# A change to a kernel

A Trainium2 kernel in raw Bass. Each change is traced through the code before it is run; then its result is given, and at the end why.

## The inputs

From the reference program:

~~~python
D_MODEL = 2048
BATCH = 1
SEQ = 256
DEPTH = 1
D_MIX = D_MODEL
HEAD_DIM = 128
ATTN_WIDTH = D_MIX // 2
N_ATTN_HEADS = ATTN_WIDTH // HEAD_DIM
ROPE_DIM = HEAD_DIM // 4
ROPE_THETA = 500000.0
DILATED_PATTERNS = ((128, 1), (512, 4), (2048, 16))
ATTN_BLOCK = 128
RNN_WIDTH = D_MIX - ATTN_WIDTH
RNN_BLOCKS = 16
RNN_BLOCK_DIM = RNN_WIDTH // RNN_BLOCKS
CONV_WIDTH = 4
RGLRU_C = 8.0
PEER_HEADS = 8
PEER_NKEYS = 128
PEER_EXPERTS = PEER_NKEYS * PEER_NKEYS
PEER_TOPK = 16
PEER_KEY_DIM = 128
PEER_TOKEN_BLOCK = 128
PLE_DIM = 256
PROJ_IN = 3 * ATTN_WIDTH + 2 * RNN_WIDTH
EPS = 1e-6
kernel_name = "hybrid_dilated_attn_rglru_peer_block"
_drawn_inputs = setup_inputs
def setup_inputs(seed: int = 0) -> dict:
    key = jax.random.key(seed)
    ks = jax.random.split(key, 26)
    def nrm(k, shape, scale):
        return jax.random.normal(k, shape, jnp.float32) * scale
    def gain(k, shape):
        return 1.0 + 0.05 * jax.random.normal(k, shape, jnp.float32)
    a0 = jax.random.uniform(ks[11], (DEPTH, RNN_WIDTH), jnp.float32, 0.9, 0.999) ** (1.0 / RGLRU_C)
    return {
        "x": nrm(ks[0], (BATCH, SEQ, D_MODEL), 1.0),
        "p": nrm(ks[1], (DEPTH, BATCH, SEQ, PLE_DIM), 1.0),
        "positions": jnp.broadcast_to(jnp.arange(SEQ, dtype=jnp.int32), (BATCH, SEQ)),
        "mix_norm": gain(ks[2], (DEPTH, D_MODEL)),
        "w_in": nrm(ks[3], (DEPTH, D_MODEL, PROJ_IN), D_MODEL ** -0.5),
        "conv_w": nrm(ks[4], (DEPTH, CONV_WIDTH, RNN_WIDTH), CONV_WIDTH ** -0.5),
        "conv_b": nrm(ks[5], (DEPTH, RNN_WIDTH), 0.02),
        "rg_wa": nrm(ks[6], (DEPTH, RNN_BLOCKS, RNN_BLOCK_DIM, RNN_BLOCK_DIM), RNN_BLOCK_DIM ** -0.5),
        "rg_ba": nrm(ks[7], (DEPTH, RNN_WIDTH), 0.02),
        "rg_wx": nrm(ks[8], (DEPTH, RNN_BLOCKS, RNN_BLOCK_DIM, RNN_BLOCK_DIM), RNN_BLOCK_DIM ** -0.5),
        "rg_bx": nrm(ks[9], (DEPTH, RNN_WIDTH), 0.02),
        "rg_lambda": jnp.log(a0) - jnp.log1p(-a0),
        "attn_out_norm": gain(ks[12], (DEPTH, ATTN_WIDTH)),
        "rnn_out_norm": gain(ks[13], (DEPTH, RNN_WIDTH)),
        "w_out": nrm(ks[14], (DEPTH, D_MIX, D_MODEL), D_MIX ** -0.5),
        "ffn_norm": gain(ks[15], (DEPTH, D_MODEL)),
        "peer_wq": nrm(ks[16], (DEPTH, D_MODEL, PEER_HEADS * 2 * PEER_KEY_DIM), D_MODEL ** -0.5),
        "peer_subkeys": nrm(ks[17], (DEPTH, PEER_HEADS, 2, PEER_NKEYS, PEER_KEY_DIM), PEER_KEY_DIM ** -0.5),
        "peer_u": nrm(ks[18], (DEPTH, PEER_EXPERTS, D_MODEL), D_MODEL ** -0.5),
        "peer_v": nrm(ks[19], (DEPTH, PEER_EXPERTS, D_MODEL), 0.5),
        "ple_norm": gain(ks[20], (DEPTH, D_MODEL)),
        "ple_w_gate": nrm(ks[21], (DEPTH, D_MODEL, D_MODEL), D_MODEL ** -0.5),
        "ple_b_gate": nrm(ks[22], (DEPTH, D_MODEL), 0.02),
        "ple_proj": nrm(ks[23], (DEPTH, PLE_DIM, D_MODEL), PLE_DIM ** -0.5),
        "final_norm": gain(ks[24], (D_MODEL,)),
    }
def setup_inputs(seed=0):
    import zlib
    import numpy as np
    out = dict(_drawn_inputs(seed))
    spreads = {}
    factors = {'rg_ba': 6.969, 'rg_bx': 5.321, 'ple_norm': 8.0, 'ple_b_gate': 49.452}
    for name, (base, spread) in spreads.items():
        noise = np.random.default_rng([zlib.crc32(name.encode()), seed]).standard_normal(out[name].shape)
        drawn = base * np.exp(spread * noise) if base else spread * noise
        out[name] = __import__('jax').numpy.asarray(drawn.astype(out[name].dtype))
    for name, factor in factors.items():
        out[name] = (out[name] * factor).astype(out[name].dtype)
    return out
~~~

## The kernel

This version passes the check below. Parts that the changes do not touch are left out, as marked.

~~~python
from contextlib import ExitStack
import numpy as np
import concourse.bass as bass
from concourse import mybir
ALU = mybir.AluOpType
ACT = mybir.ActivationFunctionType
AX_X = mybir.AxisListType.X
F32 = mybir.dt.float32
BF16 = mybir.dt.bfloat16
F32R = mybir.dt.float32r
I32 = mybir.dt.int32
U32 = mybir.dt.uint32
P = 128
S = 256
TB = S // P
D = 2048
KC = D // P
HEADS = 8
A = HEADS * P
RC = 8
ROT = 16
SCALE = float(P) ** -0.5
EPS = 1e-6
TAPS = 4
RGLRU_C = 8.0
PH = 8
HC = 2 * PH
KEYS = 128
TOPK = 16
SLOTS = PH * TOPK
NEG = -3.0e38
MASKED = -1.0e30
UW = 1024
RAW = 8
CV = 4
GE = 8
NG = 128 // GE
AHEAD = 5
U_XR = 0
U_GATE = U_XR + 16
U_QKV = U_GATE + 16
U_OUTR = U_QKV + 48
U_OUTA = U_OUTR + 16
U_WQ = U_OUTA + 16
U_U0 = U_WQ + 32
U_VU = U_U0 + 16 * AHEAD
U_V1 = U_VU + 32 * (NG - AHEAD)
U_LAST = U_V1 + 16 * (AHEAD - 1)
U_PROJ = U_LAST + 16
U_PLE = U_PROJ + 4
UNITS = U_PLE + 32
M_OUTR, M_OUTA, M_V = 6, 10, 14
M_PROJ = M_V + 4 * NG
M_PLE = M_PROJ + 4
C_MIX, C_FFN, C_PLE = 0, 16, 32
C_GA, C_GR, C_CW, C_CB, C_BA, C_BX, C_LAM = 48, 56, 64, 96, 104, 112, 120
C_FREQ = 128
C_END = 144
BESIDE2 = (0, 1, 8, 9, 10)
TAU = 6.283185307179586
TAU1 = 6.28125
TAU2 = 0.0019350051879882812
TAU3 = 3.019915981956753e-07
ROUND = 12582912.0
def beside1(i):
    return i + sum(1 for e in BESIDE2 if e < i)
def build(nc, stream, x, x_t, positions, cols, masks, w_a, w_x, subkeys, p_t, b_gate, final_norm, iota, ident, g_dram, out):
    ctx = ExitStack()
    with ctx:
        def sb(name, shape, dt=F32):
            return ctx.enter_context(nc.sbuf_tensor(name, shape, dt))
        def sem(name):
            return ctx.enter_context(nc.semaphore(name))
        bank = [ctx.enter_context(nc.psum_tensor(f"bank{i}", [P, 512], F32)) for i in range(8)]
        xop = sb("xop", [P, KC, 2, S], F32R)
        with nc.sbuf_tensor("rtmp", [P, 2, D], F32) as rtmp:
            pass
        with nc.sbuf_tensor("rop", [P, GE, 2, S], F32R) as rop:
            pass
        with nc.sbuf_tensor("hot", [P, 2, 4, P, 8], BF16) as hot:
            pass
        wop = sb("wop", [P, GE, 2, S], F32R)
        pop = sb("pop", [P, 2, 2, S], F32R)
# ... lines 84 to 92 left out
        sml = sb("sml", [P, 512])
# ... lines 94 to 103 left out
        ar = arena
# ... lines 105 to 131 left out
        stg = [ar[:, 8192:10240], ar[:, 12288:14336]]
        gt = ar[:, 10240:12288]
        irep = ar[:, 10240:10752].bitcast(BF16).rearrange("p (i t) -> p i t", t=8)
        eqb = ar[:, 10752:11776].bitcast(BF16).rearrange("p (n i t) -> p n i t", n=2, t=8)
        fnb = ar[:, 8192:10240]
        pp = ar[:, 4096:8192].rearrange("p (b d) -> p b d", b=TB)
        bias = ar[:, 10240:12288]
        xg = ar[:, 0:4096].rearrange("p (k t) -> p k t", k=KC)
        junks = [ar[:, o:o + 4096].rearrange("p (n b d) -> p n b d", n=4, b=TB) for o in (8192, 0)]
        sg = ar[:, 12288:14336].rearrange("p (n b d) -> p n b d", n=2, b=TB)
        praw = ar[:, 10240:10752].rearrange("p (c t) -> p c t", c=2)
        ring = AHEAD * GE * S
        raw_in = [sem(f"raw_in{i}") for i in range(RAW)]
        hi_done, lo_done, unit_used = sem("hi_done"), sem("lo_done"), sem("unit_used")
        col_in, const_in, bd_in, sk_in, late_in = sem("col_in"), sem("const_in"), sem("bd_in"), sem("sk_in"), sem("late_in")
        xt_in = [sem(f"xt_in{i}") for i in range(4)]
        x_in = [sem(f"x_in{i}") for i in range(TB)]
        mask_in, diag_done, bc_ready, bc_copied = sem("mask_in"), sem("diag_done"), sem("bc_ready"), sem("bc_copied")
        xg_scaled, xg_high = sem("xg_scaled"), sem("xg_high")
        mm_free, st_free, ua_free = sem("mm_free"), sem("st_free"), sem("ua_free")
        ssq_done = sem("ssq_done")
        xt_ready, xt_gain, xt_split = sem("xt_ready"), sem("xt_gain"), sem("xt_split")
        dve_step = sem("dve_step")
        trig_ready, sin_done = sem("trig_ready"), sem("sin_done")
        rope_done = sem("rope_done")
# ... lines 157 to 175 left out
        N_CONST = 4
        block = ctx.enter_context(nc.Block())
        @block.sync
        def _(sp):
            def first(b):
                sp.dma_start(raw[:, b, :], stream[b]).then_inc(raw_in[b], 16)
            first(0)
            for b in range(4):
                sp.dma_start(xtr[:, 4 * b:4 * b + 4, :], x_t[:, 4 * b:4 * b + 4, :]).then_inc(xt_in[b], 16)
                if b == 1:
                    first(1)
            first(2)
            first(3)
            for b in range(TB):
                sp.dma_start(hres[:, b, :], x[P * b:P * b + P, :]).then_inc(x_in[b], 16)
                first(4 + b)
            first(6)
            first(7)
            with sp.Fori(1, UNITS // RAW) as i:
                for b in range(RAW):
                    sp.wait_ge(lo_done, RAW * i + b - RAW + 1)
                    sp.dma_start(raw[:, b, :], stream[RAW * i + b]).then_inc(raw_in[b], 16)
            for n in range(UNITS // RAW * RAW, UNITS):
                sp.wait_ge(lo_done, n - RAW + 1)
                sp.dma_start(raw[:, n % RAW, :], stream[n]).then_inc(raw_in[n % RAW], 16)
            for b in range(TB):
                for e in range(2):
                    sp.wait_ge(y_done, 2 * b + e + 1)
                    sp.dma_start(out[P * b:P * b + P, 1024 * e:1024 * e + 1024],
                                 xs[:, b, 1024 * e:1024 * e + 1024]).then_inc(out_done, 16)
            sp.wait_ge(out_done, 64)
        @block.gpsimd
        def _(pool):
            pool.memset(ones[:], 1.0).then_inc(one_done, 1)
            with pool.Fori(0, UNITS // CV // 2) as i:
                for b in range(2 * CV):
                    pool.wait_ge(hi_done, 2 * CV * i + b + 1)
                    pool.tensor_tensor(lo[:, b % CV, :], raw[:, b, :], hi[:, b % CV, :].bitcast(F32),
                                       ALU.subtract).then_inc(lo_done, 1)
            for n in range(UNITS // (2 * CV) * 2 * CV, UNITS):
                pool.wait_ge(hi_done, n + 1)
                pool.tensor_tensor(lo[:, n % CV, :], raw[:, n % RAW, :], hi[:, n % CV, :].bitcast(F32),
                                   ALU.subtract).then_inc(lo_done, 1)
        @block.scalar
        def _(act):
            made = [0]
            def round_unit(n, k, loop):
                act.wait_ge(raw_in[k], 2 * (n - k) + 16)
                if loop or n >= CV:
                    act.wait_ge(unit_used, n - CV + 1)
                act.activation(hi[:, k % CV, :], raw[:, k, :], ACT.Copy).then_inc(hi_done, 1)
            def round_to(n):
                while made[0] <= min(n, UNITS - 1):
                    round_unit(made[0], made[0] % RAW, False)
                    made[0] += 1
# ... lines 231 to 235 left out
            def root(n, at_):
                act.wait_ge(mean_done, n + 1)
                act.activation(at_, at_, ACT.Sqrt).then_inc(root_done, 1)
            def squares(n, m, c):
                act.wait_ge(mm_free, m + 1)
                for b in range(TB):
                    ins = act.activation(junks[n - 1][:, c, b, :], hres[:, b, 512 * c:512 * c + 512], ACT.Square,
                                         accum_out=sml[:, 32 + 4 * b + c:33 + 4 * b + c])
                ins.then_inc(ssq_done, 1)
            def gains(n, c0, ks, src):
                for k in ks:
                    if k % 2 == 0 and n:
                        act.wait_ge(xt_ready, 8 * (n - 1) + k // 2 + 1)
                    if k % 2 == 0 and n != 1 and k >= 4:
                        act.wait_ge(xt_split, 8 * n + k // 2 - 1)
                    act.activation(xg[:, k, :] if n == 1 else tmp[:, k // 2 % 2, k % 2, :], src(k), ACT.Copy,
                                   scale=col[:, c0 + k:c0 + k + 1]).then_inc(xt_gain, 1)
            def turned(k):
                return bank[4 + k // 2 % 4][:, k % 2 * S:k % 2 * S + S]
# ... lines 255 to 289 left out
            def beside(m, u):
                if (m, u) == (0, 1):
                    root(1, naive)
                if (m, u) == (0, 4):
                    act.wait_ge(trig_ready, 1)
                    act.activation(sml[:, 128:192], sml[:, 64:128], ACT.Sin).then_inc(sin_done, 1)
                if (m, u) == (1, 0):
                    act.wait_ge(rm_done, 1)
                    act.dma_start(madd, masks[0]).then_inc(mask_in, 16)
                    act.dma_start(mcnt, masks[1]).then_inc(mask_in, 16)
                if m == 1 and u < 4:
                    for c in (2 * u, 2 * u + 1):
                        act.activation(ig[:, c, :], gate[:, c, :], ACT.Copy,
                                       scale=col[:, C_GR + c:C_GR + c + 1]).then_inc(rm_gain, 1)
                if m == 1 and 4 <= u < 6:
                    o = 1024 * (u - 4)
                    act.activation(rsq[:, o:o + 1024], ar[:, 12288 + o:13312 + o], ACT.Square).then_inc(rm_gain, 1)
                if (m, u) == (2, 4):
                    root(2, sml[:, 26:28])
# ... lines 309 to 317 left out
            for i in range(HEADS + 3):
# ... lines 319 to 334 left out
                if 0 <= h < HEADS:
                    act.wait_ge(pt_ready, h + 1)
                    if h >= 2:
                        act.wait_ge(pv_ready, h - 1)
                    act.activation(pt[:, h % 2, :], bank[6][:, 0:384], ACT.Copy).then_inc(pt_copied, 1)
                h = i - 3
                if 0 <= h < HEADS:
# ... lines 342 to 348 left out
            for c in range(4):
                for u in range(4):
# ... lines 351 to 355 left out
                    if c >= 1 and u == 2:
                        gains(1, C_FFN, range(4 * c - 4, 4 * c), turned)
            act.dma_start(ar[:, 4096:6144], subkeys).then_inc(sk_in, 16)
            squares(1, M_OUTA + 3, 3)
            gains(1, C_FFN, (12, 13), turned)
            root(4, sml[:, 10:12])
            gains(1, C_FFN, (14, 15), turned)
            round_to(U_WQ + CV - 1)
            for kk in range(KC // 2):
                act.wait_ge(xg_scaled, kk + 1)
                act.activation(xop[:, 2 * kk:2 * kk + 2, 0, :], xg[:, 2 * kk:2 * kk + 2, :], ACT.Copy).then_inc(xg_high, 1)
            for j in range(HC):
                round_to(U_WQ + 2 * j + 1 + CV - 1)
                act.wait_ge(unit_used, U_WQ + 2 * j + 2)
                if j >= 2:
                    act.wait_ge(key_ready, j - 1)
                act.activation(qt[:, j % 2, :], bank[j % 4][:, 0:S], ACT.Copy).then_inc(st_free, 1)
            def gelu_tile(g, j, n0):
                act.wait_ge(unit_used, n0 + 2 * j + 2)
                start = g % AHEAD * (GE * S) + j * S
                act.activation(ar[:, bass.ds(start, S)] if not isinstance(start, int) else ar[:, start:start + S],
                               bank[4 + j % 2][:, 0:S], ACT.Gelu_apprx_tanh).then_inc(ua_free, 1)
            def ahead(g, before=None):
                n0 = U_U0 + 2 * GE * g
                for j in range(GE):
                    for e in range(2):
                        off = 2 * j + e + CV - 1
                        round_unit(n0 + off, off % RAW, True)
                    if j == 0 and before is not None:
                        before()
                    gelu_tile(g, j, n0)
            act.wait_ge(key_ready, HC)
            ahead(0)
            act.wait_ge(bm_done, TB)
            act.activation(ex, ex, ACT.Exp).then_inc(eg_done, 1)
            ahead(1)
            def spread(g, j, first):
                n0, c = U_U0 + 2 * GE * g, GE * (g - 2) + j
                for e in range(2):
                    off = 2 * j + e + CV - 1
                    round_unit(n0 + off, off % RAW, True)
                gelu_tile(g, j, n0)
                b = j % 2
                for s in range(4):
                    act.wait_ge(g_ready, 4 * c + s + 1)
                    if s == 0 and not (first and j < 2):
                        act.wait_ge(g_out[b], 8 * (c - b))
                    act.activation(stg[b].rearrange("p (i t) -> p t i", t=16)[:, 4 * s:4 * s + 4, :],
                                   bank[s][:].rearrange("p (t i) -> p t i", t=4), ACT.Copy).then_inc(g_copied, 1)
                act.wait_ge(g_copied, 4 * c + 4)
                act.dma_start(g_dram[:, :, c * P:c * P + P].rearrange("g p x -> p g x") if isinstance(c, int)
                              else g_dram[:, :, bass.ds(c * P, P)].rearrange("g p x -> p g x"),
                              stg[b].rearrange("p (g x) -> p g x", g=NG)).then_inc(g_out[b], 16)
            for j in range(GE):
                spread(2, j, True)
            for j in range(GE):
                spread(3, j, False)
            def first_weights():
                act.wait_ge(g_out[0], 128)
                act.wait_ge(g_out[1], 128)
                act.dma_start(gt, g_dram[0]).then_inc(g_in, 16)
            ahead(AHEAD - 1, first_weights)
            def v_units(n0):
                for off in range(CV - 1, 16 + CV - 1):
                    round_unit(n0 + off, off % RAW, True)
            def next_weights(g):
                act.wait_ge(g_used, g)
                act.dma_start(gt, g_dram[bass.ds(g, 1)].rearrange("g p x -> p (g x)")).then_inc(g_in, 16)
            with act.Fori(0, NG - AHEAD) as g:
                next_weights(g + 1)
                n0 = U_VU + 32 * g
                v_units(n0)
                for j in range(GE):
                    for e in range(2):
                        off = 16 + 2 * j + e + CV - 1
                        round_unit(n0 + off, off % RAW, True)
                    gelu_tile(g + AHEAD, j, n0 + 16)
            with act.Fori(NG - AHEAD, NG - 1) as g:
                next_weights(g + 1)
                v_units(U_V1 + 16 * (g - (NG - AHEAD)))
            made[0] = U_LAST + CV - 1
            for c in range(4):
                for u in range(4):
                    round_to(U_LAST + 4 * c + u + CV - 1)
                    if c >= 1 and u == 1:
                        squares(2, M_PROJ - 4 + c - 1, c - 1)
                    if c >= 1 and u == 2:
                        gains(2, C_PLE, range(4 * c - 4, 4 * c), turned)
            act.wait_ge(wexp_done, 4 * NG)
            act.dma_start(fnb, final_norm).then_inc(late_in, 16)
            act.dma_start(bias, b_gate).then_inc(late_in, 16)
            squares(2, M_PROJ - 1, 3)
            for m in range(4):
                round_to(U_PROJ + m + CV - 1)
                act.wait_ge(unit_used, U_PROJ + m + 1)
                for b in range(TB):
                    ins = act.activation(pp[:, b, 512 * m:512 * m + 512], bank[m % 2 * 2 + b][:], ACT.Copy)
                ins.then_inc(mm_free, 1)
                if m == 1:
                    gains(2, C_PLE, range(12, KC), turned)
            root(5, sml[:, 12:14])
            def sigmoids(m):
                act.wait_ge(mm_free, M_PLE + m + 1)
                for b in range(TB):
                    act.activation(sg[:, m % 2, b], sg[:, m % 2, b], ACT.Sigmoid).then_inc(sig_done, 1)
            def last_squares(m):
                for b in range(TB):
                    act.wait_ge(ple_done, 2 * m + b + 1)
                    act.activation(xs[:, b, 512 * m:512 * m + 512], hres[:, b, 512 * m:512 * m + 512], ACT.Square,
                                   accum_out=sml[:, 32 + 4 * b + m:33 + 4 * b + m]).then_inc(ssq_done, 1)
            for m in range(4):
                for u in range(8):
                    round_to(U_PLE + 8 * m + u + CV - 1)
                    if m >= 1 and u == 1:
                        sigmoids(m - 1)
                    if m >= 1 and u == 3:
                        last_squares(m - 1)
            sigmoids(3)
            act.activation(sml[:, 500:501], ones[:, 0:1], ACT.Sqrt)
            last_squares(3)
            root(6, sml[:, 482:484])
        @block.tensor
        def _(pe):
            def wide(n, k, pair, x_of, first, last, loop=True):
                pe.wait_ge(lo_done, n + 1)
                for e in range(2):
                    xk = x_of(e)
                    for b in range(TB):
                        acc = bank[2 * pair + b][:]
                        wh, wl = hi[:, k, 512 * e:512 * e + 512], lo[:, k, 512 * e:512 * e + 512]
                        xh, xl = xk[:, 0, P * b:P * b + P], xk[:, 1, P * b:P * b + P]
                        pe.matmul(acc, xh, wh, start=first and e == 0, stop=False)
                        pe.matmul(acc, xh, wl, start=False, stop=False)
                        ins = pe.matmul(acc, xl, wh, start=False, stop=last and e == 1)
                ins.then_inc(unit_used, 1)
            def tall(n, k, acc, half, pairs=None):
                pe.wait_ge(lo_done, n + 1)
                for e in range(8):
                    if pairs is not None and e % 2 == 0:
                        pe.wait_ge(xt_split, pairs + 4 * half + e // 2 + 1)
                    xk = xop[:, 8 * half + e]
                    wh, wl = hi[:, k, P * e:P * e + P], lo[:, k, P * e:P * e + P]
                    pe.matmul(acc, wh, xk[:, 0, :], start=half == 0 and e == 0, stop=False)
                    pe.matmul(acc, wh, xk[:, 1, :], start=False, stop=False)
                    ins = pe.matmul(acc, wl, xk[:, 0, :], start=False, stop=half == 1 and e == 7)
                ins.then_inc(unit_used, 1)
            def chunk(m, n0, units, x_of, loop=False, pair=None, weights=None, beside=None):
                pair = m % 2 if pair is None else pair
                if loop or m >= 2:
                    pe.wait_ge(mm_free, m - 1)
                for u in range(units):
                    if weights is not None:
                        pe.wait_ge(wexp_done, weights + u + 1)
                    wide(n0 + u, ((n0 if isinstance(n0, int) else 0) + u) % CV, pair, lambda e, u=u: x_of(2 * u + e),
                         u == 0, u == units - 1)
                    if u == 1 and beside is not None:
                        beside()
            def turn(n, c):
                pe.wait_ge(mm_free, (M_V, M_PROJ)[n - 1] - 3 + c)
                for kk in (2 * c, 2 * c + 1):
                    if kk >= 4:
                        pe.wait_ge(xt_gain, 16 * n + 2 * kk - 6)
                    for e in range(2):
                        for b in range(TB):
                            k = 2 * kk + e
                            ins = pe.transpose(bank[4 + kk % 4][:, S * e + P * b:S * e + P * b + P],
                                               hres[:, b, P * k:P * k + P], idn[:])
                    ins.then_inc(xt_ready, 1)
            def broadcast(n):
                pe.wait_ge(diag_done, n + 1)
                if n:
                    pe.wait_ge(xt_gain, KC + 10)
                for b in range(TB):
                    ins = pe.matmul(bank[4][:, P * b:P * b + P], ones[:], grest[:, P * b:P * b + P], start=True, stop=True)
                ins.then_inc(bc_ready, 1)
            pe.wait_ge(one_done, 1)
            for j in range(2 * RC):
# ... lines 533 to 538 left out
                if j == RC + 1:
                    pe.wait_ge(bd_in, 64)
                    pe.wait_ge(conv_done, 1)
                    for n in range(2 * RC):
                        if n >= 4:
                            pe.wait_ge(gates_done, n - 3)
                        pe.matmul(bank[4 + n % 4][:, 0:S], bd[:, n // RC, n % RC, :], xc[:, n % RC, :],
                                  start=True, stop=True).then_inc(bd_ready, 1)
            pe.wait_ge(st_free, 16)
            chunk(0, U_QKV, 8, lambda k: xop[:, k])
# ... lines 549 to 558 left out
            def side_unit(n):
                m, u = n // 4, n % 4
                if u == 0:
                    pe.wait_ge(mm_free, M_OUTR + m - 1)
                wide(U_OUTR + n, n % CV, m % 2, lambda e: rop[:, 2 * u + e], u == 0, u == 3)
            pe.wait_ge(const_in, 16 * N_CONST)
            pe.wait_ge(rnn_split, 1)
            for i in range(HEADS + 3):
# ... lines 567 to 580 left out
                if 0 <= h < HEADS:
# ... lines 582 to 585 left out
                    pe.matmul(bank[5][:, 0:P], qh[:, 0:P], kh[:, 0:P], start=True, stop=True)
                    pe.matmul(bank[5][:, P:384], qh[:, P:S], kh, start=True, stop=True).then_inc(sc_ready, 1)
                h = i - 2
                if 0 <= h < HEADS:
# ... lines 590 to 596 left out
                if 0 <= h < HEADS:
                    pe.wait_ge(pt_copied, h + 1)
                    pe.wait_ge(mm_free, 6)
                    if h >= 1:
                        pe.wait_ge(pv_gain, h)
# ... lines 602 to 604 left out
                    pe.matmul(bank[7][:, P:S], v0, pr[:, P:S], start=True, stop=False)
                    pe.matmul(bank[7][:, P:S], v1, pr[:, S:384], start=False, stop=True).then_inc(pv_ready, 1)
                side_unit(beside1(i + 1) - 1)
            def attended(k):
                pe.wait_ge(at_split, k + 1)
                return xop[:, GE + k]
            chunk(M_OUTA, U_OUTA, 4, attended)
            pe.wait_ge(asum_ready, 1)
            for b in range(TB):
                ins = pe.matmul(bank[7][:, 256 + 2 * b:257 + 2 * b], sqsum[:, P * b:P * b + P], ones[:, 0:1],
                                start=True, stop=True)
            ins.then_inc(asum_out, 1)
            for c in range(1, 4):
                chunk(M_OUTA + c, U_OUTA + 4 * c, 4, lambda k: xop[:, GE + k], beside=lambda: turn(1, c - 1))
            turn(1, 3)
            broadcast(1)
            def key_scores(j):
                pe.wait_ge(st_free, 16 + j + 1)
                if j >= 2:
                    pe.wait_ge(key_read, j - 1)
                for b in range(TB):
                    ins = pe.matmul(bank[6 + j % 2][:, P * b:P * b + P], qt[:, j % 2, P * b:P * b + P],
                                    skey[:, j, :], start=True, stop=True)
                ins.then_inc(key_ready, 1)
            for j in range(HC):
                if j >= 4:
                    pe.wait_ge(st_free, 16 + j - 3)
                for u in range(2):
                    tall(U_WQ + 2 * j + u, (2 * j + u) % CV, bank[j % 4][:, 0:S], u, 8 if j == 0 else None)
                if j == 0:
                    pe.wait_ge(sk_in, 16)
                if j >= 2:
                    key_scores(j - 2)
            key_scores(HC - 2)
            key_scores(HC - 1)
            def expert_pair(n0, t, each=None):
                for b in range(2):
                    if not isinstance(t, int) or t + b >= 2:
                        pe.wait_ge(ua_free, t + b - 1)
                    for u in range(2):
                        tall(n0 + 2 * b + u, 2 * b + u, bank[4 + b][:, 0:S], u)
                    if each:
                        each(b)
            def spread(c, first):
                for s in range(4):
                    if s % 2 == 0:
                        pe.wait_ge(hot_done, 2 * c + s // 2 + 1)
                    if not first:
                        pe.wait_ge(g_copied, 4 * c + s - 3)
                    for k in range(4):
                        rows = hot[:, s // 2, :, :, 4 * (s % 2) + k]
                        for part in range(3):
                            ins = pe.matmul(bank[s][:, P * k:P * k + P], rows[:, 0], rows[:, 1 + part],
                                            start=part == 0, stop=part == 2)
                    ins.then_inc(g_ready, 1)
# ... lines 660 to 675 left out
            def values(g, n0):
                with pe.Fori(0, 2) as q:
                    for e in range(2):
                        chunk(M_V + 4 * g + 2 * q + e, n0 + 8 * q + 4 * e, 4, lambda k: wop[:, k], True, e,
                              weights=4 * g)
            with pe.Fori(0, NG - AHEAD) as g:
                values(g, U_VU + 32 * g)
                with pe.Fori(0, GE // 2) as q:
                    expert_pair(U_VU + 32 * g + 16 + 4 * q, GE * (g + AHEAD) + 2 * q)
            with pe.Fori(NG - AHEAD, NG - 1) as g:
                values(g, U_V1 + 16 * (g - (NG - AHEAD)))
            for c in range(4):
                chunk(M_PROJ - 4 + c, U_LAST + 4 * c, 4, lambda k: wop[:, k], weights=4 * (NG - 1),
                      beside=(lambda: turn(2, c - 1)) if c else None)
            for m in range(4):
                chunk(M_PROJ + m, U_PROJ + m, 1, lambda k: pop[:, k])
                if m == 1:
                    turn(2, 3)
            def gained(k):
                pe.wait_ge(xt_split, 16 + k // 2 + 1)
                return xop[:, k]
            for m in range(4):
                chunk(M_PLE + m, U_PLE + 8 * m, 8, gained)
        @block.vector
        def _(dve):
            steps, issued = [0], [0]
            def link(ins):
                steps[0] = steps[0] + 1
                issued[0] += 1
                ins.then_inc(dve_step, 1)
                dve.wait_ge(dve_step, steps[0])
            def ts(out_, in_, s1, s2, op0, op1=ALU.bypass):
                return dve.tensor_scalar(out_, in_, s1, s2, op0, op1)
            def tt(out_, a_, b_, op):
                return dve.tensor_tensor(out_, a_, b_, op)
            def stt(out_, a_, s_, b_, op0, op1, **kw):
                return dve.scalar_tensor_tensor(out_, a_, s_, b_, op0, op1, **kw)
            def rstd(n, dst, src, width):
                ts(dst, src, 1.0 / width, EPS, ALU.mult, ALU.add).then_inc(mean_done, 1)
                dve.wait_ge(root_done, n + 1)
                link(dve.reciprocal(dst, dst))
            def split_pair(n, kk):
                dve.wait_ge(xt_gain, 16 * n + 2 * kk + 2)
                src = tmp[:, kk % 2]
                link(dve.tensor_copy(xop[:, 2 * kk:2 * kk + 2, 0, :], src))
                tt(xop[:, 2 * kk:2 * kk + 2, 1, :], src, xop[:, 2 * kk:2 * kk + 2, 0, :].bitcast(F32),
                   ALU.subtract).then_inc(xt_split, 1)
            def diagonal(n, r):
                for b in range(TB):
                    ins = ts(grest[:, P * b:P * b + P], idn[:], r[:, b:b + 1], None, ALU.mult)
                ins.then_inc(diag_done, 1)
                dve.wait_ge(bc_ready, n + 1)
                link(dve.tensor_copy(bc[:], bank[4][:, 0:S]))
            def scale_tile(dst, src, sem_):
                tt(dst, src, bc[:], ALU.mult).then_inc(sem_, 1)
# ... lines 731 to 761 left out
            def gate_tile(c):
                dve.wait_ge(unit_used, U_GATE + 2 * c + 2)
                scale_tile(gate[:, c, :], bank[c % 4][:, 0:S], st_free)
# ... lines 765 to 832 left out
            def add_mixed(m, end, r):
                dve.wait_ge(unit_used, end)
                o = 512 * ((m - M_OUTR) % 4)
                for b in range(TB):
                    ins = stt(hres[:, b, o:o + 512], bank[m % 2 * 2 + b][:], r[:, b:b + 1], hres[:, b, o:o + 512],
                              ALU.mult, ALU.add)
                ins.then_inc(mm_free, 1)
# ... lines 840 to 894 left out
            def mean_square(r):
                link(dve.tensor_reduce(r, sml[:, 32:40].rearrange("p (b m) -> p b m", b=TB), AX_X, ALU.add))
# ... lines 897 to 939 left out
                                 tks[:, b, j, :].unsqueeze(1).to_broadcast([P, TOPK, TOPK]), ALU.add)
                    link(ins)
                    ins = top16([(cand[:, 2 * (h % 2) + b].rearrange("p a b -> p (a b)"), tkw[:, b, :], best[:, b, h, :],
                                  pos[:, b, TOPK * h:TOPK * h + TOPK]) for b in range(TB)], None, None)
                    link(ins)
            link(dve.tensor_copy(ar[:, 9216:9728], ar[:, 8704:9216].bitcast(U32)))
            for b in range(TB):
                i2 = tkf[:, b].rearrange("p (h c) k -> p h c k", c=2)
                exb = ex[:, b, :].rearrange("p (h k) -> p h k", k=TOPK)
                tt(exb, best[:, b], best[:, b, :, 0:1].to_broadcast([P, PH, TOPK]), ALU.subtract).then_inc(bm_done, 1)
                qd = tmp[:, 1, :, 0:P]
                link(ts(eq[:, 0:1].rearrange("p n a b -> p (n a b)")[:, 0:P].bitcast(U32), pos[:, b, :], 4, None,
                        ALU.logical_shift_right))
# ... lines 953 to 978 left out
            def hot_rows(q, b):
                at_ = bass.ds(8 * q, 8) if not isinstance(q, int) else slice(8 * q, 8 * q + 8)
                if not isinstance(q, int) or q >= 2:
                    dve.wait_ge(g_ready, 2 * q - 2)
                def over(row):
                    return row.unsqueeze(1).to_broadcast([P, P, 8])
                tt(hot[:, b, 0], irep, over(keyb[:, 1, at_]), ALU.is_equal)
                link(tt(eqb[:, b], irep, over(keyb[:, 0, at_]), ALU.is_equal))
                for part in range(3):
                    ins = tt(hot[:, b, 1 + part], eqb[:, b], over(gpart[:, part, at_]), ALU.mult)
                ins.then_inc(hot_done, 1)
# ... lines 990 to 997 left out
            def weigh(g):
                dve.wait_ge(g_in, 16 * g + 16)
                a4 = ar[:, bass.ds(g % AHEAD * (GE * S), GE * S)].rearrange("p (j c t) -> p j c t", j=GE, t=16)
                tt(a4, a4, gt.rearrange("p (c j t) -> p j c t", j=GE, t=16), ALU.mult).then_inc(g_used, 1)
            def split_weights(g, n0):
                dve.wait_ge(g_used, g + 1)
                w3 = ar[:, bass.ds(g % AHEAD * (GE * S), GE * S)].rearrange("p (j t) -> p j t", t=S)
                for u in range(4):
                    if n0 is not None:
                        dve.wait_ge(unit_used, n0 + u + 1)
                    two = slice(2 * u, 2 * u + 2)
                    link(ts(wop[:, two, 0, :], w3[:, two, :], 1.0, None, ALU.mult))
                    tt(wop[:, two, 1, :], w3[:, two, :], wop[:, two, 0, :].bitcast(F32),
                       ALU.subtract).then_inc(wexp_done, 1)
            def add_values(n0, chunks):
                for c in chunks:
                    dve.wait_ge(unit_used, n0 + 4 * c + 4)
                    for b in range(TB):
                        ins = tt(hres[:, b, 512 * c:512 * c + 512], bank[c % 2 * 2 + b][:],
                                 hres[:, b, 512 * c:512 * c + 512], ALU.add)
                    ins.then_inc(mm_free, 1)
            dve.wait_ge(g_ready, 64)
            dve.wait_ge(ua_free, GE)
            weigh(0)
            split_weights(0, None)
            def between(g, n0, wait):
                add_values(n0, (0, 1))
                if wait:
                    dve.wait_ge(ua_free, GE * (g + 2))
                weigh(g + 1)
                add_values(n0, (2,))
                split_weights(g + 1, n0 + 12)
                add_values(n0, (3,))
# ... lines 1031 to 1043 left out
                    split_pair(2, 2 * c - 1)
            split_pair(2, 6)
            split_pair(2, 7)
            dve.wait_ge(ssq_done, 1 + 4 + 4)
            mean_square(sml[:, 12:14])
            rstd(5, sml[:, 12:14], sml[:, 12:14], D)
            dve.wait_ge(late_in, 32)
            for m in range(4):
                dve.wait_ge(unit_used, U_PLE + 8 * m + 8)
                for b in range(TB):
                    ins = stt(sg[:, m % 2, b, :], bank[m % 2 * 2 + b][:], sml[:, 12 + b:13 + b],
                              bias[:, 512 * m:512 * m + 512], ALU.mult, ALU.add)
                ins.then_inc(mm_free, 1)
                for b in range(TB):
                    g_, h_ = sg[:, m % 2, b], hres[:, b, 512 * m:512 * m + 512]
# ... lines 1059 to 1069 left out
_OUT = (1, S, D)
def wide_units(w, n0, n1):
    k, n = w.shape
    t = w.reshape(k // 256, 2, P, n // 512, 512).transpose(3, 0, 2, 1, 4)
    return t.reshape(-1, P, UW)[n0:n1]
def tall_units(w):
    k, n = w.shape
    return w.reshape(k // 1024, 8, P, n // P, P).transpose(3, 0, 2, 1, 4).reshape(-1, P, UW)
def kernel(**inputs):
    import concourse.bacc as bacc
    from concourse.bass_utils import run_bass_kernel_spmd
    a = {n: np.asarray(v) for n, v in inputs.items()}
    w_in, w_out = a["w_in"][0], a["w_out"][0]
    u, v = a["peer_u"][0], a["peer_v"][0]
    u_groups = tall_units(u.T).reshape(NG, 16, P, UW)
    v_groups = (v.reshape(NG, 4, 2, P, 4, 512).transpose(0, 4, 1, 3, 2, 5).reshape(NG, 16, P, UW))
    parts = [tall_units(w_in[:, 3 * A:]), wide_units(w_in[:, 0:3 * A], 0, 48),
             wide_units(w_out[A:], 0, 16), wide_units(w_out[0:A], 0, 16), tall_units(a["peer_wq"][0])]
    parts += [u_groups[g] for g in range(AHEAD)]
    for g in range(NG - AHEAD):
        parts += [v_groups[g], u_groups[g + AHEAD]]
    parts += [v_groups[g] for g in range(NG - AHEAD, NG)]
    parts += [wide_units(a["ple_proj"][0], 0, 4), wide_units(a["ple_w_gate"][0], 0, 32)]
    stream = np.concatenate(parts)
    def by_channel(t):
        return t.reshape(-1, P).T
    half = np.arange(ROT, dtype=np.float32)
    freq = (np.float32(500000.0) ** (-half * np.float32(2.0) / np.float32(2 * ROT))).astype(np.float32)
    cols = np.concatenate([by_channel(a["mix_norm"][0]), by_channel(a["ffn_norm"][0]), by_channel(a["ple_norm"][0]),
# ... lines 1099 to 1105 left out
    masks = np.stack([np.where(count > 0, 0.0, MASKED).astype(np.float32), count])
# ... lines 1107 to 1114 left out
    }
    arrays = {n: np.ascontiguousarray(t) for n, t in arrays.items()}
    nc = bacc.Bacc("TRN2", target_bir_lowering=False, num_devices=1)
    aps = {n: nc.dram_tensor(f"in_{n}", t.shape, mybir.dt.from_np(t.dtype), kind="ExternalInput").ap()
           for n, t in arrays.items()}
    g_dram = nc.dram_tensor("spread", (NG, P, 16 * P), F32, kind="Internal").ap()
    out = nc.dram_tensor("out", (S, D), F32, kind="ExternalOutput").ap()
    build(nc, **aps, g_dram=g_dram, out=out)
    r = run_bass_kernel_spmd(nc, [{f"in_{n}": t for n, t in arrays.items()}], core_ids=[0])
    return r.results[0]["out"].reshape(_OUT)
~~~

## The check

Each version is built for the chip and then run in the instruction-level simulator with its race detector on. The run must end, and the outputs must be finite and agree with the reference within bounds. A version can fail by a data race, a semaphore race, a deadlock, NaN or inf, wrong values, a read of memory that it has not written, or a refusal by the build. The simulator fills memory that was never written with NaN and refuses most reads of bytes that still belong to an earlier tile.

## Change 1, to the kernel above

~~~diff
--- before.py
+++ after.py
@@ -41,17 +41,16 @@
 U_QKV = U_GATE + 16
 U_OUTR = U_QKV + 48
 U_OUTA = U_OUTR + 16
-U_WQ = U_OUTA + 16
+U_PROJ = U_OUTA + 16
+U_WQ = U_PROJ + 4
 U_U0 = U_WQ + 32
 U_VU = U_U0 + 16 * AHEAD
 U_V1 = U_VU + 32 * (NG - AHEAD)
 U_LAST = U_V1 + 16 * (AHEAD - 1)
-U_PROJ = U_LAST + 16
-U_PLE = U_PROJ + 4
+U_PLE = U_LAST + 16
 UNITS = U_PLE + 32
-M_OUTR, M_OUTA, M_V = 6, 10, 14
-M_PROJ = M_V + 4 * NG
-M_PLE = M_PROJ + 4
+M_OUTR, M_OUTA, M_PROJ, M_V = 6, 10, 14, 18
+M_PLE = M_V + 4 * NG
 C_MIX, C_FFN, C_PLE = 0, 16, 32
 C_GA, C_GR, C_CW, C_CB, C_BA, C_BX, C_LAM = 48, 56, 64, 96, 104, 112, 120
 C_FREQ = 128
@@ -64,7 +63,7 @@
 ROUND = 12582912.0
 def beside1(i):
     return i + sum(1 for e in BESIDE2 if e < i)
-def build(nc, stream, x, x_t, positions, cols, masks, w_a, w_x, subkeys, p_t, b_gate, final_norm, iota, ident, g_dram, out):
+def build(nc, stream, x, x_t, positions, cols, masks, w_a, w_x, subkeys, p_t, b_gate, final_norm, iota, ident, g_dram, held, out):
     ctx = ExitStack()
     with ctx:
         def sb(name, shape, dt=F32):
@@ -135,6 +134,7 @@
         eqb = ar[:, 10752:11776].bitcast(BF16).rearrange("p (n i t) -> p n i t", n=2, t=8)
         fnb = ar[:, 8192:10240]
         pp = ar[:, 4096:8192].rearrange("p (b d) -> p b d", b=TB)
+        pst = [ar[:, o:o + 2048].rearrange("p (b d) -> p b d", b=TB) for o in (6144, 12288)]
         bias = ar[:, 10240:12288]
         xg = ar[:, 0:4096].rearrange("p (k t) -> p k t", k=KC)
         junks = [ar[:, o:o + 4096].rearrange("p (n b d) -> p n b d", n=4, b=TB) for o in (8192, 0)]
@@ -147,7 +147,7 @@
         xt_in = [sem(f"xt_in{i}") for i in range(4)]
         x_in = [sem(f"x_in{i}") for i in range(TB)]
         mask_in, diag_done, bc_ready, bc_copied = sem("mask_in"), sem("diag_done"), sem("bc_ready"), sem("bc_copied")
-        xg_scaled, xg_high = sem("xg_scaled"), sem("xg_high")
+        xg_scaled, xg_high, pp_out = sem("xg_scaled"), sem("xg_high"), sem("pp_out")
         mm_free, st_free, ua_free = sem("mm_free"), sem("st_free"), sem("ua_free")
         ssq_done = sem("ssq_done")
         xt_ready, xt_gain, xt_split = sem("xt_ready"), sem("xt_gain"), sem("xt_split")
@@ -359,11 +359,23 @@
             squares(1, M_OUTA + 3, 3)
             gains(1, C_FFN, (12, 13), turned)
             root(4, sml[:, 10:12])
+            def project(m):
+                act.wait_ge(unit_used, U_PROJ + m + 1)
+                for b in range(TB):
+                    ins = act.activation(pst[m // 2][:, b, 512 * (m % 2):512 * (m % 2) + 512], bank[m % 2 * 2 + b][:], ACT.Copy)
+                ins.then_inc(mm_free, 1)
+                if m % 2 == 1:
+                    act.wait_ge(mm_free, M_PROJ + m + 1)
+                    act.dma_start(held[:, :, 512 * (m - 1):512 * (m + 1)], pst[m // 2]).then_inc(pp_out, 16)
+                round_to(U_PROJ + m + CV)
+            project(0)
             gains(1, C_FFN, (14, 15), turned)
-            round_to(U_WQ + CV - 1)
+            project(1)
             for kk in range(KC // 2):
                 act.wait_ge(xg_scaled, kk + 1)
                 act.activation(xop[:, 2 * kk:2 * kk + 2, 0, :], xg[:, 2 * kk:2 * kk + 2, :], ACT.Copy).then_inc(xg_high, 1)
+                if kk in (1, 4):
+                    project(2 + kk // 4)
             for j in range(HC):
                 round_to(U_WQ + 2 * j + 1 + CV - 1)
                 act.wait_ge(unit_used, U_WQ + 2 * j + 2)
@@ -380,11 +392,12 @@
                 for j in range(GE):
                     for e in range(2):
                         off = 2 * j + e + CV - 1
-                        round_unit(n0 + off, off % RAW, True)
+                        round_unit(n0 + off, (U_U0 + off) % RAW, True)
                     if j == 0 and before is not None:
                         before()
                     gelu_tile(g, j, n0)
             act.wait_ge(key_ready, HC)
+            act.wait_ge(pp_out, 32)
             ahead(0)
             act.wait_ge(bm_done, TB)
             act.activation(ex, ex, ACT.Exp).then_inc(eg_done, 1)
@@ -393,7 +406,7 @@
                 n0, c = U_U0 + 2 * GE * g, GE * (g - 2) + j
                 for e in range(2):
                     off = 2 * j + e + CV - 1
-                    round_unit(n0 + off, off % RAW, True)
+                    round_unit(n0 + off, (U_U0 + off) % RAW, True)
                 gelu_tile(g, j, n0)
                 b = j % 2
                 for s in range(4):
@@ -417,7 +430,7 @@
             ahead(AHEAD - 1, first_weights)
             def v_units(n0):
                 for off in range(CV - 1, 16 + CV - 1):
-                    round_unit(n0 + off, off % RAW, True)
+                    round_unit(n0 + off, (U_U0 + off) % RAW, True)
             def next_weights(g):
                 act.wait_ge(g_used, g)
                 act.dma_start(gt, g_dram[bass.ds(g, 1)].rearrange("g p x -> p (g x)")).then_inc(g_in, 16)
@@ -428,7 +441,7 @@
                 for j in range(GE):
                     for e in range(2):
                         off = 16 + 2 * j + e + CV - 1
-                        round_unit(n0 + off, off % RAW, True)
+                        round_unit(n0 + off, (U_U0 + off) % RAW, True)
                     gelu_tile(g + AHEAD, j, n0 + 16)
             with act.Fori(NG - AHEAD, NG - 1) as g:
                 next_weights(g + 1)
@@ -438,22 +451,14 @@
                 for u in range(4):
                     round_to(U_LAST + 4 * c + u + CV - 1)
                     if c >= 1 and u == 1:
-                        squares(2, M_PROJ - 4 + c - 1, c - 1)
+                        squares(2, M_PLE - 4 + c - 1, c - 1)
                     if c >= 1 and u == 2:
                         gains(2, C_PLE, range(4 * c - 4, 4 * c), turned)
             act.wait_ge(wexp_done, 4 * NG)
             act.dma_start(fnb, final_norm).then_inc(late_in, 16)
             act.dma_start(bias, b_gate).then_inc(late_in, 16)
-            squares(2, M_PROJ - 1, 3)
-            for m in range(4):
-                round_to(U_PROJ + m + CV - 1)
-                act.wait_ge(unit_used, U_PROJ + m + 1)
-                for b in range(TB):
-                    ins = act.activation(pp[:, b, 512 * m:512 * m + 512], bank[m % 2 * 2 + b][:], ACT.Copy)
-                ins.then_inc(mm_free, 1)
-                if m == 1:
-                    gains(2, C_PLE, range(12, KC), turned)
-            root(5, sml[:, 12:14])
+            act.dma_start(pp, held).then_inc(late_in, 16)
+            squares(2, M_PLE - 1, 3)
             def sigmoids(m):
                 act.wait_ge(mm_free, M_PLE + m + 1)
                 for b in range(TB):
@@ -466,6 +471,10 @@
             for m in range(4):
                 for u in range(8):
                     round_to(U_PLE + 8 * m + u + CV - 1)
+                    if (m, u) == (0, 1):
+                        gains(2, C_PLE, range(12, KC), turned)
+                    if (m, u) == (0, 3):
+                        root(5, sml[:, 12:14])
                     if m >= 1 and u == 1:
                         sigmoids(m - 1)
                     if m >= 1 and u == 3:
@@ -511,7 +520,7 @@
                     if u == 1 and beside is not None:
                         beside()
             def turn(n, c):
-                pe.wait_ge(mm_free, (M_V, M_PROJ)[n - 1] - 3 + c)
+                pe.wait_ge(mm_free, (M_PROJ, M_PLE)[n - 1] - 3 + c)
                 for kk in (2 * c, 2 * c + 1):
                     if kk >= 4:
                         pe.wait_ge(xt_gain, 16 * n + 2 * kk - 6)
@@ -616,8 +625,12 @@
             ins.then_inc(asum_out, 1)
             for c in range(1, 4):
                 chunk(M_OUTA + c, U_OUTA + 4 * c, 4, lambda k: xop[:, GE + k], beside=lambda: turn(1, c - 1))
-            turn(1, 3)
-            broadcast(1)
+            for m in range(4):
+                chunk(M_PROJ + m, U_PROJ + m, 1, lambda k: pop[:, k])
+                if m == 0:
+                    turn(1, 3)
+                if m == 1:
+                    broadcast(1)
             def key_scores(j):
                 pe.wait_ge(st_free, 16 + j + 1)
                 if j >= 2:
@@ -685,17 +698,13 @@
             with pe.Fori(NG - AHEAD, NG - 1) as g:
                 values(g, U_V1 + 16 * (g - (NG - AHEAD)))
             for c in range(4):
-                chunk(M_PROJ - 4 + c, U_LAST + 4 * c, 4, lambda k: wop[:, k], weights=4 * (NG - 1),
+                chunk(M_PLE - 4 + c, U_LAST + 4 * c, 4, lambda k: wop[:, k], weights=4 * (NG - 1),
                       beside=(lambda: turn(2, c - 1)) if c else None)
-            for m in range(4):
-                chunk(M_PROJ + m, U_PROJ + m, 1, lambda k: pop[:, k])
-                if m == 1:
-                    turn(2, 3)
             def gained(k):
                 pe.wait_ge(xt_split, 16 + k // 2 + 1)
                 return xop[:, k]
             for m in range(4):
-                chunk(M_PLE + m, U_PLE + 8 * m, 8, gained)
+                chunk(M_PLE + m, U_PLE + 8 * m, 8, gained, beside=(lambda: turn(2, 3)) if m == 0 else None)
         @block.vector
         def _(dve):
             steps, issued = [0], [0]
@@ -1047,7 +1056,7 @@
             dve.wait_ge(ssq_done, 1 + 4 + 4)
             mean_square(sml[:, 12:14])
             rstd(5, sml[:, 12:14], sml[:, 12:14], D)
-            dve.wait_ge(late_in, 32)
+            dve.wait_ge(late_in, 48)
             for m in range(4):
                 dve.wait_ge(unit_used, U_PLE + 8 * m + 8)
                 for b in range(TB):
@@ -1084,12 +1093,13 @@
     u_groups = tall_units(u.T).reshape(NG, 16, P, UW)
     v_groups = (v.reshape(NG, 4, 2, P, 4, 512).transpose(0, 4, 1, 3, 2, 5).reshape(NG, 16, P, UW))
     parts = [tall_units(w_in[:, 3 * A:]), wide_units(w_in[:, 0:3 * A], 0, 48),
-             wide_units(w_out[A:], 0, 16), wide_units(w_out[0:A], 0, 16), tall_units(a["peer_wq"][0])]
+             wide_units(w_out[A:], 0, 16), wide_units(w_out[0:A], 0, 16),
+             wide_units(a["ple_proj"][0], 0, 4), tall_units(a["peer_wq"][0])]
     parts += [u_groups[g] for g in range(AHEAD)]
     for g in range(NG - AHEAD):
         parts += [v_groups[g], u_groups[g + AHEAD]]
     parts += [v_groups[g] for g in range(NG - AHEAD, NG)]
-    parts += [wide_units(a["ple_proj"][0], 0, 4), wide_units(a["ple_w_gate"][0], 0, 32)]
+    parts += [wide_units(a["ple_w_gate"][0], 0, 32)]
     stream = np.concatenate(parts)
     def by_channel(t):
         return t.reshape(-1, P).T
@@ -1118,7 +1128,8 @@
     aps = {n: nc.dram_tensor(f"in_{n}", t.shape, mybir.dt.from_np(t.dtype), kind="ExternalInput").ap()
            for n, t in arrays.items()}
     g_dram = nc.dram_tensor("spread", (NG, P, 16 * P), F32, kind="Internal").ap()
+    held = nc.dram_tensor("held", (P, TB, D), F32, kind="Internal").ap()
     out = nc.dram_tensor("out", (S, D), F32, kind="ExternalOutput").ap()
-    build(nc, **aps, g_dram=g_dram, out=out)
+    build(nc, **aps, g_dram=g_dram, held=held, out=out)
     r = run_bass_kernel_spmd(nc, [{f"in_{n}": t for n, t in arrays.items()}], core_ids=[0])
     return r.results[0]["out"].reshape(_OUT)
~~~

### Trace

1. The diff in order.
   - Constants: `U_PROJ` becomes 112, `U_WQ` 116, `U_U0` 148, `U_VU` 228, `U_V1` 580, `U_LAST` 644. `U_PLE` stays 660 and `UNITS` 692. `M_PROJ` becomes 14, `M_V` 18, `M_PLE` 82.
   - New DRAM tensor `held`; new views `pst` over arena 6144:8192 and 12288:14336; new semaphore `pp_out`.
   - Scalar: `project(m)` copies banks `m % 2 * 2 + b` into `pst`, increments `mm_free`, sends two DMAs and rounds units. The calls sit before and after `gains(1, C_FFN, (14, 15), ...)` and after `kk` 1 and 4 of the `xg_high` loop.
   - Raw slot index becomes `(U_U0 + off) % RAW`; wait `pp_out` 32 before `ahead(0)`.
   - Tail: the old projection loop goes, `pp` is loaded from `held`, and the last gains and `root(5)` move into the PLE loop.
   - Tensor: four PROJ chunks after OUTA, with `turn(1, 3)` after m=0 and `broadcast(1)` after m=1; `turn(2, 3)` goes beside PLE chunk 0.
   - Vector: `late_in` 48. Host: stream order, `held`.

2. Stream order. The host puts `ple_proj` (4 units) after the OUTA units and before `peer_wq`. The sum 16+16+48+16+16 is 112, so PROJ is 112..115 and WQ starts at 116. The end is 660+32 = 692. Order and constants agree.

3. Raw slots. `n0` is now 4 mod 8. For `ahead(0)`, off 3: n = 151, k = 151 % 8 = 7, wait `raw_in[7]` at 2*144+16 = 304 = 16*19, the nineteenth load of slot 7 (units 7, 15, ..., 151). For `v_units` at g=0: n = 231, k = 7, wait 464 = 16*29, and 231 is the 29th. The last loop keeps 580+16x, which is 4 or 12 mod 16, so still 4 mod 8. `made[0]` = 647 uses the exact residue. `hi[:, k % CV, :]` has 148 % 4 = 0, so the tensor side's slots `2 * b + u` and `(0 + u) % CV` remain right. Closed.

4. Rounding around PROJ. The OUTA loop ends with `round_to` up to about U_OUTA+15+3 = 114 (part of that loop is left out). `project(0)` waits `unit_used` 113, then rounds through 116, whose slot wait is `unit_used` 113. `project(1)` rounds 117 after 114, `project(2)` 118 after 115, `project(3)` 119 after 116. 119 = U_WQ+3, what the removed `round_to(U_WQ + CV - 1)` reached. On the tensor side PROJ3 needs `lo_done` 116, from unit 115, rounded in `project(0)`. No cycle.

5. `mm_free`. Can two engines' increments be confused? Vector releases chunks 10..13, giving 14. `squares(1, M_OUTA + 3, 3)` waits for 14 before `project(0)` on the same queue, so Scalar's 15..18 come after. Chunk 14 waits 13, chunk 15 waits 14, chunk 16 waits 15 (`project(0)` done with banks 0,1), chunk 17 waits 16. Chunk 18 (first V) waits 17, and the second waits 18. Vector's first `add_values` follows a V chunk that needs 17; by then later step 9 places `project(3)` long before. Closed.

6. Progress between PE and Scalar. PE after PROJ0 runs `turn(1, 3)`: `mm_free` 14, `xt_gain` 22 and 24, given by gains of k ≤ 7. `gains(12, 13)` waits for `xt_ready` 7, which needs only `turn(1, 3)`. `project(0)` comes after `root(4)`, which waits for Vector's mean, and itself needs only PROJ0. `broadcast(1)` waits `diag_done` 2 and `xt_gain` 26, then PROJ2, PROJ3. Bank 4 for the broadcast is apart from `turn(1, 3)`'s banks 6 and 7. `project(2)` waits `unit_used` 115, after the broadcast. No cycle in the printed lines.

7. Staging. `pst[0]` at 6144:8192 does not touch subkeys at 4096:6144 or `xg` at 0:4096. `pst[1]` at 12288:14336 equals `stg[1]`, next used by Scalar after `act.wait_ge(pp_out, 32)`. The `mm_free` wait for M_PROJ+m+1 (16, 18) makes the DMA see finished copies. `held` columns are 0:1024 and 1024:2048. Whether the top-k scratch shares 12288:14336 is decided in lines left out.

8. `pop`. It is read by PE much earlier than before. The writer is in lines left out. The printed Scalar code after the OUTA loop, and all of sync and gpsimd, hold no `p_t` load, and `junks[0]` covers `praw` (10240:10752) at c=2. That suggests the split is early, but the printed lines do not prove its order.

9. Bank reuse between PROJ and the WQ phase. PROJ2 (chunk 16, pair 0) leaves its result in banks 0 and 1. PROJ3 uses banks 2 and 3. PE then runs `tall(U_WQ + 2 * j + u, ..., bank[j % 4][:, 0:S], u, 8 if j == 0 else None)`. For j=0 this writes bank 0 with `start=True`. What makes PE wait for `project(2)` to have read bank 0? Ahead of the `tall` calls the loop waits `st_free` only for `j >= 4`. Inside `tall` the waits are `lo_done` 117 and `xt_split` 9. Unit 116 is rounded in `project(0)`, so `lo_done` 117 says nothing about `project(2)`. No `mm_free` wait stands here; PROJ3's own is 16, one short of `project(2)`'s increment, which is the 17th.

10. Can `xt_split` 9 order it? The ninth split is pair 0 of the second norm. Its high half is written by Scalar at `kk == 0` (`xg_high` 1). `project(2)` runs only after `kk == 1`'s copy. The Vector line that turns `xg_high` into `xt_split` is left out; a per-pair wait, matching PE's per-pair waits, would cover only `kk == 0`. Even a wait for `xg_high` 2 would not cover `project(2)`; it takes 3 or more. So PE may write bank 0, columns 0:256, while Scalar still has to read all 512 columns of it or is reading them. The Trainium skill's PSUM page says TensorE writing and ScalarE reading one bank and quadrant at once raises a collision and that the reader gets wrong data.

11. The other banks. Bank 1 is first rewritten at j=1, after half 1 of j=0 has waited `xt_split` 16, which needs all eight `xg_high`, hence after `project(2)` and `project(3)` at `kk` 1 and 4. Banks 2 and 3 likewise. Only bank 0 is open. In the earlier code these banks were last read by Vector's `add_mixed`, ahead of Vector's own splits, so `xt_split` covered them; the new reader is Scalar, which is where that cover goes.

12. Tail. `turn(2, 3)` waits `mm_free` 82, `xt_gain` 38 and 40, all earlier. At (0, 1) Scalar has rounded 664 needing `unit_used` 661, then waits `xt_ready` 15, produced after PE's u=1. PE units 6 and 7 need splits 23 and 24, fed by those gains. `root(5)` at (0, 3) waits for a mean that Vector computes after its pair 7 split. No cycle. `pp` at 4096:8192 is loaded after `wexp_done` 64; group 15 sits in ring slot 0 and `junks[1]` is 0:4096. `late_in` 48 counts all three DMAs.

13. Weighing. Slots, counts, stream order and the tail close. The fault is the unordered pair of `project(2)`'s read of bank 0 and the first WQ matmul's write. It rests on one unseen Vector line having the ordinary per-pair wait. The forecast is a data race on PSUM bank 0; less certain are the unseen users of arena 12288:14336 and `pop`, which would also be races.

Verdict before the run: it fails with a data race (chance of passing: 17 in 100).

### Result

The version failed with a data race.

~~~text
PsumBankConflict: PSUM bank conflict (core 0): PE WRITE(bank0) and the earlier Activation READ(bank0) both use PSUM bank 0, partitions 0-31, and nothing orders them: the earlier instruction is Activation instruction #275 and engine PE is only synchronized with Activation instructions through #273.
Prior Instruction I-843 : ACT Activation wait:S[unit_used]>=115 out=[dt.float32@arena_set+12288:[[14336, 128], [1, 512]]] in=[dt.float32@bank0_set:[[512, 128], [1, 512]], 0, 1, 0] func=ActivationFunctionType.Copy 
Current Instruction I-4302 :  PE Matmult wait:S[xt_split]>=9 out=[dt.float32@bank0_set:[[512, 128], [1, 256]]] in=[dt.float32r@xop_set:[[8192, 128], [1, 256]], dt.float32r@hi_set:[[4096, 128], [1, 128]]] start_tensor_calc=True stop_tensor_calc=False tile_size=(128, 128) tile_position=(0, 0) 
~~~

## Trying a fix

Steps 9 and 10 found it. Activation instruction #275, waiting `unit_used` 115, is `project(2)`'s bank 0 read; I-4302 is the first WQ `tall`, whose `xt_split` 9 reaches only #273. PE must wait for `mm_free` 17 there, and 18 before j=2's bank 2.

~~~diff
--- before.py
+++ after.py
@@ -641,4 +641,6 @@
                 ins.then_inc(key_ready, 1)
             for j in range(HC):
+                if j in (0, 2):
+                    pe.wait_ge(mm_free, M_PROJ + 3 + j // 2)
                 if j >= 4:
                     pe.wait_ge(st_free, 16 + j - 3)
~~~

Counts 17 and 18 are the releases of `project(2)` and `project(3)`, so the banks are read before WQ rewrites them. `project(2)` needs `unit_used` 115 and earlier Vector work, and PE has issued PROJ2 and PROJ3 before waiting, so no cycle shows. The risk left is an unseen Vector user of arena 6144:8192 or 12288:14336 that races with the DMAs into `held`, which only Scalar waits for. A pass is likelier than not. Chance of passing: 73 in 100.

The patched version failed with a data race.

~~~text
RaceCondition: Single-core race (core 0)
WRITE(arena) without proper synchronization with prior op READ(arena) that updates pp_out to 32, but this WRITE only waited on pp_out >= 0. The prior op is SDMA packets on HWDGE queue of Activation (qActDynamicHW) engines 0,1,2,3,4,5,6,7,8,9,10,11,12,13,14,15 (#13 on engine 0).
Prior Instruction I-858 : ACT DMACopy wait:S[mm_free]>=18 out=[dt.float32@held_set+1024:[[2048, 256], [1, 1], [1, 1024]]] in=[dt.float32@arena_set+12288:[[14336, 128], [1024, 2], [1, 1024]]] queue=qActDynamicHW mode=Copy oob_is_err=True cce_op=AluOpType.bypass single_packet=False ant_dge_precooked=False  update:S[pp_out]+=16
[cut]
~~~

### A second try, on top of the first

The bank 0 conflict is gone; a fault that it hid now shows. I-858 is `project(3)`'s DMA, waiting `mm_free` 18: it reads `pst[1]`, arena 12288:14336, into `held` and brings `pp_out` to 32. A later write to the arena has waited for `pp_out` 0. The message is cut before naming it; likely it is Vector's left-out key or top-k scratch. Change 1 put `act.wait_ge(pp_out, 32)` only before `ahead(0)`, after `key_ready` HC, so nothing in Vector's key phase follows the DMAs. A repair must order Vector too. Which Vector write it is does not show in the printed lines, so Scalar waits right after `project(3)`, at `kk == 4`. Its `xg_high` 6 to 8 and `st_free` 17, through `key_ready` 1, then carry the order, for `pst[0]` as well. The old wait becomes needless.

~~~diff
--- before.py
+++ after.py
@@ -377,4 +377,6 @@
                 if kk in (1, 4):
                     project(2 + kk // 4)
+                if kk == 4:
+                    act.wait_ge(pp_out, 32)
             for j in range(HC):
                 round_to(U_WQ + 2 * j + 1 + CV - 1)
@@ -398,5 +400,4 @@
                     gelu_tile(g, j, n0)
             act.wait_ge(key_ready, HC)
-            act.wait_ge(pp_out, 32)
             ahead(0)
             act.wait_ge(bm_done, TB)
~~~

Both DMAs are issued before the wait and depend on nothing later, and 32 is their full count, so it ends. Key work that follows `key_ready` 1 now follows the DMAs' reads, and Scalar's later writes to `stg[1]` and load from `held` still do. The risks are a left-out Vector write made before its waits for `xg_high` 6 and `key_ready`, and a fault in the later phases that has not shown yet. A pass is likelier than not. Chance of passing: 77 in 100.

The patched version passed the check.

The pass confirms that waiting for both DMAs before `xg_high` 6 orders the arena write that the second run reported; it does not show which write that was. The second try guessed at left-out lines there. The patched version was not run on a chip. It cures both faults with more order than they ask for: Scalar's last three `xg_high` copies wait for DMAs whose bytes they do not touch. The first try was wrong that PE must also wait for `mm_free` 18 before j=2: by step 11, half 1 of j=0 already waits for `xt_split` 16, which follows `project(3)`, if Vector waits pair by pair in the left-out line. That wait was never tested alone.

## Why change 1 failed

Two engines may not use one PSUM bank and quadrant unordered; the PSUM page of the Trainium skill gives the rule and the message applies it. Before the change the last reader of bank 0 was likely Vector's `add_mixed`, ahead of the splits that PE waits for.

The second run showed another fault. A DMA goes on reading its source after the issuing queue has moved on, so a write to those bytes on any engine must be ordered after that read is complete, as the DMA's full completion count shows. The view `pst` and the DMAs that read it are new with change 1, which gave the order to Scalar's own later work but not to Vector's key phase. That the reported write is Vector's is inferred, since the message is cut and the lines are left out.

A chip would be harmed too when the bank accesses overlap: the skill page reports a collision error, and wrong data for the reader. If the arena write overlaps the DMA, `held` can take the new bytes in place of the projection.

The trace in hindsight. The forecast was right, by the right cause, which steps 9 and 10 decided.

Two false steps. Step 3: "580+16x, which is 4 or 12 mod 16"; 580 = 36*16+4, so it is always 4 mod 16, and its conclusion mod 8 stands. Step 5: "later step 9 places `project(3)`"; step 11 does.

Step 10 guessed a per-pair Vector wait in left-out lines; synchronization only through #273 supports it. Step 11's account of `add_mixed` as the earlier reader also rests partly on left-out order.

Step 7's doubt about 12288:14336 was a real second hazard, as the second run showed. Step 8's doubt on `pop` is settled for the simulator: the patched version leaves it alone and passes.

To carry over. When PSUM chunks are moved in front of a phase that reuses their banks, find for each bank its last reader, and check that the first new write is ordered after that reader has completed, by its own increment or by a later one that follows it, particularly where the reader has moved to another engine. Do the same for a staging area that a DMA reads: each engine that writes there next must be ordered after the DMA has finished reading it, as its full count shows.
